# A change to a kernel

A Trainium2 kernel in Tile for eight cores. Each change is traced through the code before it is run; then its result is given, and at the end why.

## The inputs

From the reference program:

~~~python
D_MODEL = 1024
BATCH = 1
SEQ = 1024
DEPTH = 1
EPS = 1e-6
SSM_WIDTH = 512
SSM_GROUP = 16
SSM_GROUPS = SSM_WIDTH // SSM_GROUP
SSM_STATE = 64
DT_MIN = 1e-3
DT_MAX = 1e-1
NSA_HEADS = 8
NSA_KV_HEADS = 2
GQA_RATIO = NSA_HEADS // NSA_KV_HEADS
HEAD_DIM = 64
NSA_WIDTH = NSA_HEADS * HEAD_DIM
KV_WIDTH = NSA_KV_HEADS * HEAD_DIM
CMP_LEN = 32
CMP_STRIDE = 16
CMP_HIDDEN = 256
SLC_LEN = 64
N_SEL = 16
N_LOCAL = 2
WINDOW = 512
Q_BLOCK = 128
BIG = 1e4
REL_BUCKETS = 32
REL_MAX_DIST = 128
D_FF = -(-8 * D_MODEL // (3 * 256)) * 256
IN_SIZES = [SSM_WIDTH, NSA_WIDTH] + [KV_WIDTH] * 6 + [3 * NSA_HEADS, 2 * D_MODEL]
IN_COLS = sum(IN_SIZES)
IN_SPLITS = [int(v) for v in np.cumsum(IN_SIZES)[:-1]]
kernel_name = "hybrid_s5_nsa_gated_block"
~~~

The reference program's inputs, by name, type and shape, before any split over the cores:

~~~text
x: bfloat16 [1, 1024, 1024]
norm_mix_g: bfloat16 [1, 1024]
w_in: bfloat16 [1, 1024, 3864]
ssm_a_re: bfloat16 [1, 32, 64]
ssm_a_im: bfloat16 [1, 32, 64]
ssm_log_dt: bfloat16 [1, 32]
ssm_b_re: bfloat16 [1, 32, 64, 16]
ssm_b_im: bfloat16 [1, 32, 64, 16]
ssm_c_re: bfloat16 [1, 32, 16, 64]
ssm_c_im: bfloat16 [1, 32, 16, 64]
ssm_d: bfloat16 [1, 512]
ssm_w_glu: bfloat16 [1, 512, 512]
w_up_ssm: bfloat16 [1, 512, 1024]
cmp_pos_k: bfloat16 [1, 32, 64]
cmp_pos_v: bfloat16 [1, 32, 64]
cmp_w1_k: bfloat16 [1, 2048, 256]
cmp_w2_k: bfloat16 [1, 256, 64]
cmp_w1_v: bfloat16 [1, 2048, 256]
cmp_w2_v: bfloat16 [1, 256, 64]
rel_bias: bfloat16 [32, 8]
w_up_nsa: bfloat16 [1, 512, 1024]
w_out: bfloat16 [1, 1024, 1024]
norm_ffn_g: bfloat16 [1, 1024]
w_ffn_gate: bfloat16 [1, 1024, 2816]
w_ffn_up: bfloat16 [1, 1024, 2816]
w_ffn_down: bfloat16 [1, 2816, 1024]
norm_final_g: bfloat16 [1024]
~~~

## The kernel

This version passes the check below. Parts that the changes do not touch are left out, as marked.

~~~python
import math
import numpy as np
import ml_dtypes
import concourse.bass as bass
from concourse import mybir
BF = mybir.dt.bfloat16
F32 = mybir.dt.float32
AF = mybir.ActivationFunctionType
OP = mybir.AluOpType
AX = mybir.AxisListType
NEG = -1e30
TWO_PI = 2.0 * math.pi
MAGIC = 12582912.0
EPS = 1e-6
GROUPS = [list(range(8))]
SBUF_BYTES = 207 * 1024
S5_BYTES = 52 * 1024
def input_shard_spec():
    a = ("core_a", "core_b", "hbm")
    return {
        "x": (None, a, None),
        "ssm_a_re": (None, a, None),
# ... lines 23 to 32 left out
    }
def _bucket(d):
    n = np.maximum(d, 0)
    nf = np.maximum(n, 1).astype(np.float32)
    large = 16 + (np.log(nf / np.float32(16)) / np.float32(math.log(128 / 16)) * np.float32(16)).astype(np.int32)
    large = np.minimum(large, 31)
    return np.where(n < 16, n, large)
def _onehot(d):
    oh = np.zeros((33, d.size), np.float32)
    b = _bucket(d)
    ok = d >= 0
    oh[b[ok], np.nonzero(ok)[0]] += 1.0
    oh[31, ok] -= 1.0
    oh[32, ~ok] = 1.0
    return oh
def _bf(a):
    return np.ascontiguousarray(a).astype(ml_dtypes.bfloat16)
def kernel(tc, ins, outs):
    nc = tc.nc
    V, S, P, T, D = nc.vector, nc.scalar, nc.gpsimd, nc.tensor, nc.sync
# ... lines 53 to 79 left out
    with (
        tc.sbuf_pool(name="all", bufs=1) as kp,
        tc.tile_pool(name="dram", bufs=1, space=bass.MemoryType.DRAM) as dp,
        tc.psum_pool(name="psb", bufs=2) as pb,
        tc.psum_pool(name="pss", bufs=4) as pss,
    ):
        def big(nm):
            return pb.tile([128, 1024], F32, name=nm, tag="big")
        def sm(nm, dt=F32):
            return pss.tile([128, 512 if dt == F32 else 1024], dt, name=nm, tag="sm")
        plan = {"phase": 0.0, "s5": 0.0}
        arenas = {"main": (0, SBUF_BYTES - S5_BYTES, []), "s5": (SBUF_BYTES - S5_BYTES, SBUF_BYTES, [])}
        def room(shape, dt, arena="main"):
            lo_, hi_, tiles = arenas[arena]
            n = int(np.prod(shape[1:])) * (4 if dt == F32 else 2)
            n = (n + 31) // 32 * 32
            at = lo_
            for lo, hi in sorted((o, o + s_) for o, s_, e_ in tiles if e_ >= plan["s5" if arena == "s5" else "phase"]) + [(hi_, hi_)]:
                if lo - at >= n:
                    return at, n
                at = max(at, hi)
            return None, n
        def sb(shape, dt, nm, end=9, arena="main"):
            off, n = room(shape, dt, arena)
            assert off is not None, (nm, n, plan["phase"])
            arenas[arena][2].append((off, n, end))
            return kp.tile(shape, dt, name=nm, offset=off, tag="at_" + nm, bufs=1)
        def phase(p):
            plan["phase"] = p
        x = sb([128, 1024], BF, "x")
        kk = sb([128, 8, 3, 128], BF, "kk")
        vv = sb([128, 8, 131], BF, "vv")
        qq = sb([128, 8, 128], BF, "qq")
        uq = sb([64, 8, 128], BF, "uq")
        hg = sb([128, 8, 64], BF, "hg")
        z = sb([128, 8, 64], BF, "z")
        oall = sb([128, 8, 64], BF, "oall")
        with tc.collective(replica_groups=GROUPS, shared_outs=[t_[:] for t_ in (kk, vv, qq, uq, hg, z, oall)], sems=7) as cc:
            sems = list(cc.sems)
            def exchange(dst, src, **pattern):
                sem = sems.pop(0)
                inc = cc.remote_dma_broadcast_einops(dst, src, remote_sem=sem, **pattern)
                cc.wait_inc(sem, inc, acquire=[dst])
            def a2a(dst, src, pattern):
                exchange(dst, src, rearrange=pattern)
            chain = []
            def bulk(out, in_, depth=2):
                d_ = D.dma_start(out=out, in_=in_)
                if len(chain) >= depth:
                    tc.add_manual_dep(d_.ins, chain[-depth].ins.name, mybir.DependencyInfo(mybir.DependencyClass.Sync, mybir.DependencyReason.DATA), reason="bulk chain")
                chain.append(d_)
# ... lines 131 to 146 left out
            CC = sb([64, 256], BF, "CC", 3.9)
# ... lines 148 to 157 left out
            wkv = sb([128, 8, 792], BF, "wkv", 0)
# ... lines 159 to 168 left out
            tab = sb([33, 1], BF, "tab", 0)
            V.memset(tab[:], NEG)
            P.dma_start(out=tab[0:32, :], in_=ins["rel_bias"][:, :])
            oht = sb([33, 752], BF, "oht", 0)
            D.dma_start(out=oht[:], in_=d_oh[:, :])
            wq = sb([128, 8, 512], BF, "wq", 0)
            for k in range(0, 8, 4):
                D.dma_start(out=wq[:, k:k + 4], in_=wr[:, k:k + 4, 512:1024])
            post = sb([32, 128], BF, "post", 3.9)
            D.dma_start(out=post[:, 0:64], in_=ins["cmp_pos_k"][0])
            D.dma_start(out=post[:, 64:128], in_=ins["cmp_pos_v"][0])
            dvec = sb([128, 4], BF, "dvec", 3.9)
            for b in range(8):
                D.dma_start(out=dvec[16 * b:16 * b + 16, :], in_=ins["ssm_d"][0].rearrange("(g c) -> c g", g=4))
            wu_ = sb([128, 8, 512], BF, "wu_", 0)
            for k in range(0, 8, 4):
                D.dma_start(out=wu_[:, k:k + 4], in_=wr[:, k:k + 4, 0:512])
# ... lines 186 to 189 left out
            hpi = sb([128, 1], F32, "hpi", 4, arena="s5")
            V.memset(hpi[:], 0.5 * math.pi)
            w2m = sb([128, 8, 192], BF, "w2m", 1)
            P.memset(w2m[:], 0.0)
            vct = sb([128, 2, 64], BF, "vct", 4)
            P.memset(vct[:], 0.0)
            kct = sb([128, 64], BF, "kct", 4)
# ... lines 197 to 199 left out
            fz = sb([128, 128], BF, "fz", 4)
            P.memset(fz[:], 0.0)
            P.memset(fz[32:33, :], NEG)
            Gc = sb([128, 4, 129], BF, "Gc", 4, arena="s5")
            Gs = sb([128, 4, 129], BF, "Gs", 4, arena="s5")
            P.memset(Gc[:, :, 0:1], 0.0)
            P.memset(Gs[:, :, 0:1], 0.0)
            def rstd_of(src, nm, junk):
                ss = sb([128, 1], F32, "ss_" + nm)
                S.activation(junk, src, AF.Square, accum_out=ss[:])
                ms = sb([128, 1], F32, "ms_" + nm)
                V.tensor_scalar(ms[:], ss[:], 1.0 / 1024, EPS, OP.mult, OP.add)
                r = sb([128, 1], F32, "r_" + nm)
                P.tensor_tensor(r[:], ms[:], mhalf[:], OP.pow)
                return r
# ... lines 215 to 224 left out
            gsel = sb([128, 2], F32, "gsel", 1)
            d_gs = nc.inline_tensor(np.concatenate([np.tile(np.array([[1.0, 0.0]], np.float32), (4 * 128, 1)),
                                                    np.tile(np.array([[0.0, 1.0]], np.float32), (4 * 128, 1))]), name="c_gsel")
            pid = D.partition_id()
            D.dma_start(out=gsel[:], in_=d_gs[bass.ds(pid * 128, 128), :])
            wbr = []
            for t in range(4):
                t_ = sb([128, 8, 512], BF, "wbr%d" % t, 4)
                for h in range(2):
                    bulk(t_[:, 4 * h:4 * h + 4], wr[:, 4 * h:4 * h + 4, 1816 + 512 * t:1816 + 512 * t + 512])
                wbr.append(t_)
# ... lines 236 to 238 left out
            wdr = ins["w_ffn_down"][0].rearrange("(m p) n -> p m n", p=128)
            def ffn_tile(shape, nm, end):
                for arena in ("main", "s5"):
                    if (arena == "main" or plan["phase"] > 4) and room(shape, BF, arena)[0] is not None:
                        return sb(shape, BF, nm, end, arena)
                return None
            def ffn_loads():
                for c in range(11):
                    if c not in wgu:
                        t_ = ffn_tile([128, 2, 8, 256], "wgu%d" % c, 6.005 + 0.01 * c)
                        if t_ is None:
                            return
                        wgu[c] = t_
                        bulk(t_[:, 0], wgr[:, :, 256 * c:256 * c + 256])
                        bulk(t_[:, 1], wur[:, :, 256 * c:256 * c + 256])
                for c in range(11):
                    if c not in wdt:
                        t_ = ffn_tile([128, 2, 1024], "wd%d" % c, 6.505 + 0.01 * c)
                        if t_ is None:
                            return
                        wdt[c] = t_
                        bulk(t_[:], wdr[:, 2 * c:2 * c + 2])
            def sf(shape, nm, dt=F32):
                return sb(shape, dt, nm, 4, arena="s5")
            s5v = {}
            def s5_setup():
                are, aim = lam[:, 0:4], lam[:, 4:8]
                sh3 = [128, 4, 16]
                def rnd(dst, src, E=V):
                    k_ = sf(list(dst.shape), "rk%d" % rnd.n)
                    rnd.n += 1
                    E.tensor_scalar(k_[:], src, MAGIC, None, OP.add)
                    E.tensor_scalar(k_[:], k_[:], MAGIC, None, OP.subtract)
                    E.tensor_tensor(dst, src, k_[:], OP.subtract)
# ... lines 273 to 317 left out
                R_ = sf(sh3, "R_", BF)
                I_ = sf(sh3, "I_", BF)
# ... lines 320 to 323 left out
                def cplx(nm, i0, n, a_, b_2, op):
                    o = sf([128, 4, n, 16], nm, BF)
                    sh = [128, 4, n, 16]
                    u1, u2 = (c_[:, 0:64 * n].rearrange("p (g n c) -> p g n c", g=4, n=n) for c_ in cpl)
                    V.tensor_tensor(u1, R_[:, :, i0:i0 + n].unsqueeze(3).to_broadcast(sh), a_[:].unsqueeze(2).to_broadcast(sh), OP.mult)
                    yield
                    V.tensor_tensor(u2, I_[:, :, i0:i0 + n].unsqueeze(3).to_broadcast(sh), b_2[:].unsqueeze(2).to_broadcast(sh), OP.mult)
                    yield
                    V.tensor_tensor(o[:], u1, u2, op)
                    yield
                    return o
                CB = yield from cplx("CB", 8, 8, Cb, Ca, OP.subtract)
# ... lines 336 to 370 left out
                S.activation(angj[:, 1], angj[:, 0], AF.Abs)
                tjs = sf([128, 2, 512], "tjs")
                S.activation(tjs[:, 0], angj[:, 0], AF.Sin, scale=TWO_PI)
                S.activation(tjs[:, 1], angj[:, 1], AF.Sin, scale=-TWO_PI, bias=hpi[:])
                sinT, cosT = tjs[:, 0], tjs[:, 1]
                PB = yield from cplx("PB", 7, 8, bs, bx, OP.add)
                PBx = yield from cplx("PBx", 7, 8, bx, bs, OP.subtract)
                CA = yield from cplx("CA", 0, 16, Ca, Cb, OP.add)
                psp = sm("ps_pt", BF)
                PT = sf([128, 8, 128], "PT", BF)
# ... lines 381 to 396 left out
                MT = sf([128, 4, 128], "MT", BF)
# ... lines 398 to 404 left out
            def s5_run():
                PT, MT, rho, CA, CB, cosT, sinT = (s5v[n] for n in ("PT", "MT", "rho", "CA", "CB", "cosT", "sinT"))
                uqf = uq[:].rearrange("p r t -> p (r t)")
                uqs = uqf.rearrange("p (j s) -> p s j", s=8)
                psU = sm("ps_U")
                for g in range(4):
                    for b in range(8):
                        T.matmul(psU[:, 128 * g:128 * g + 128], wselt[:, g, 112 - 16 * b:240 - 16 * b], uqs[:, 7 - b],
                                 start=(b == 0), stop=(b == 7))
                U = sf([128, 4, 128], "U", BF)
                S.copy(U[:].rearrange("p g j -> p (g j)"), psU[:])
                yield
                psX = big("ps_X")
                for g in range(4):
                    T.matmul(psX[:, 128 * g:128 * g + 128], PT[:, g], U[:, g], start=True, stop=True)
                for g in range(4):
                    T.matmul(psX[:, 512 + 128 * g:512 + 128 * g + 128], PT[:, 4 + g], U[:, g], start=True, stop=True)
                W1 = sf([128, 512], "W1")
                W2 = sf([128, 512], "W2")
                V.tensor_tensor(W1[:], cosT, psX[:, 0:512], OP.mult)
                V.tensor_tensor(W2[:], sinT, psX[:, 512:1024], OP.mult)
                V.tensor_tensor(W1[:], W1[:], W2[:], OP.subtract)
                G = sf([128, 512], "G")
                V.tensor_tensor_scan(G[:], rho[:].rearrange("p g j -> p (g j)"), W1[:], 0.0, OP.mult, OP.add)
                yield
                Gv = G[:].rearrange("p (g j) -> p g j", g=4)
                V.tensor_tensor(Gc[:, :, 1:129], Gv, cosT.rearrange("p (g j) -> p g j", g=4), OP.mult)
                V.tensor_tensor(Gs[:, :, 1:129], Gv, sinT.rearrange("p (g j) -> p g j", g=4), OP.mult)
                psY = sm("ps_Y")
                for g in range(4):
                    o = psY[:, 128 * g:128 * g + 128]
                    T.matmul(o, U[:, g], MT[:, g], start=True, stop=False)
                    T.matmul(o, Gc[:, g, 0:128], CA[:, g, 8:16].rearrange("p n c -> p (n c)"), start=False, stop=False)
                    T.matmul(o, Gs[:, g, 0:128], CB[:, g].rearrange("p n c -> p (n c)"), start=False, stop=True)
                y32 = W2
                S.copy(y32[:], psY[:])
                yield
                y2 = W1
                V.tensor_tensor(y2[:], y32[:], y32[:], OP.mult)
                V.tensor_scalar(y2[:], y2[:], 0.044715, 1.0, OP.mult, OP.add)
                V.tensor_tensor(y2[:], y2[:], y32[:], OP.mult)
                S.activation(y2[:], y2[:], AF.Tanh, scale=math.sqrt(2.0 / math.pi))
                V.tensor_scalar(y32[:], y32[:], 0.5, None, OP.mult)
                zsend = sb([128, 8, 64], BF, "zsend", 4, arena="s5")
                for g in range(4):
                    V.scalar_tensor_tensor(zsend[:, :, 16 * g:16 * g + 16], y2[:, 128 * g:128 * g + 128].rearrange("p (t c) -> p t c", t=8), 1.0,
                                           y32[:, 128 * g:128 * g + 128].rearrange("p (t c) -> p t c", t=8), OP.add, OP.mult)
                a2a(z[:], zsend[:], "R (S j) t f -> S (j t) R f")
            fill = s5_setup()
            def step(n):
                for _ in range(n):
                    if next(fill, "end") == "end":
                        return
            order = tc.manual_schedule(engines={mybir.EngineType.PE, mybir.EngineType.DVE, mybir.EngineType.Activation, mybir.EngineType.Pool})
            order.__enter__()
# ... lines 460 to 469 left out
            hhi = sb([128, 8, 128], BF, "hhi", 4)
            hlo = sb([128, 8, 128], BF, "hlo", 0)
            for hh in range(2):
# ... lines 473 to 475 left out
                V.tensor_tensor(hlo[:, sl], prod[:, sl], hhi[:, sl], OP.subtract)
# ... lines 477 to 493 left out
            step(4)
            pkv1 = sm("ps_kv1")
            pkv2 = sm("ps_kv2")
            for hl, h_ in enumerate((hhi, hlo)):
                for k in range(8):
                    if hl == 0:
                        T.matmul(pkv1[:, 0:512], h_[:, k], wkv[:, k, 0:512], start=(k == 0), stop=False, skip_group_check=True)
                        T.matmul(pkv2[:, 0:280], h_[:, k], wkv[:, k, 512:792], start=(k == 0), stop=False, skip_group_check=True)
                    else:
                        T.matmul(pkv1[:, 256:384], h_[:, k], wkv[:, k, 256:384], start=False, stop=(k == 7), skip_group_check=True)
                        T.matmul(pkv2[:, 0:128], h_[:, k], wkv[:, k, 512:640], start=False, stop=(k == 7), skip_group_check=True)
# ... lines 505 to 510 left out
            vsend = sb([128, 8, 131], BF, "vsend", 0)
# ... lines 512 to 520 left out
            pq = sm("ps_q")
            def q_mm(hl):
                for k in range(8):
                    T.matmul(pq[:], (hhi, hlo)[hl][:, k], wq[:, k], start=(hl == 0 and k == 0), stop=(hl == 1 and k == 7))
            q_mm(0)
            ksend = sb([128, 8, 3, 128], BF, "ksend", 0)
            for g in range(2):
                psk = sm("ps_kt%d" % g, BF)
                for t in range(3):
                    T.transpose(psk[:, 128 * t:128 * t + 128], kx[t][:, g], ident)
                ksv = ksend[:, 4 * g:4 * g + 4].rearrange("p r t f -> p r (t f)")
                e_ = V.tensor_copy if g == 0 else S.copy
                e_(ksv, psk[:, 0:384].unsqueeze(1).to_broadcast([128, 4, 384]))
            a2a(kk[:], ksend[:], "R p S t f -> S p R t f")
            psr = big("ps_tab")
            T.matmul(psr[0:1, 0:368], tab[:], oht[:, 0:368], start=True, stop=True)
            T.matmul(psr[0:1, 512:896], tab[:], oht[:, 368:752], start=True, stop=True)
            rows = sb([1, 752], BF, "rows", 0)
            S.copy(rows[:, 0:368], psr[0:1, 0:368])
            S.copy(rows[:, 368:752], psr[0:1, 512:896])
            drow = dp.tile([1, 752], BF, name="drow")
            D.dma_start(out=drow[:], in_=rows[:])
            hk = sb([128, 256], BF, "hk", 4)
            dra = drow[:]
            D.dma_start(out=hk[:], in_=bass.AP(dra.tensor, dra.offset + 368, [[1, 128], [1, 256]]))
            D.dma_start(out=fz[0:16, :], in_=bass.AP(dra.tensor, dra.offset, [[16, 16], [1, 128]]))
            q_mm(1)
            step(4)
# ... lines 549 to 553 left out
            pu = sm("ps_u")
            for k in range(8):
                T.matmul(pu[:], hhi[:, k], wu_[:, k], start=(k == 0), stop=(k == 7))
# ... lines 557 to 564 left out
            step(2)
# ... lines 566 to 570 left out
            usend = sb([64, 8, 128], BF, "usend", 0)
            psutv = psut[0:64, :].rearrange("p (s t) -> p s t", s=8)
            V.tensor_copy(usend[:, 0:4], psutv[:, 0:4])
            S.copy(usend[:, 4:8], psutv[:, 4:8])
            a2a(uq[:], usend[:], "R p S f -> S p R f")
            psp_ = sm("ps_pos", BF)
# ... lines 577 to 579 left out
            step(4)
# ... lines 581 to 601 left out
            step(1000)
# ... lines 603 to 618 left out
            gT = sb([128, 4, 512], BF, "gT", 5)
            def branch_gate(qd):
                pg = sm("pg")
                for k in range(8):
                    T.matmul(pg[:], hhi[:, k], wbr[qd][:, k], start=(k == 0), stop=(k == 7))
                S.activation(gT[:, qd], pg[:], AF.Tanh, scale=r05[:])
            qsw = sb([128, 8, 128], BF, "qsw", 4)
# ... lines 626 to 631 left out
            run = s5_run()
            osend = sb([128, 8, 64], BF, "osend", 4)
            sums = sb([128, 8, 3], F32, "sums", 4)
            mx = sb([128, 8, 3], F32, "mx", 4)
            obuf = sb([128, 8, 192], F32, "obuf", 4)
            eP = [sb([128, 1024], BF, "eP%d" % b, 4) for b in range(3)]
            pTs = [sb([128, 1024], BF, "pTs%d" % b, 4) for b in range(3)]
            eC = sb([128, 8, 64], BF, "eC", 4)
            pCT = sb([128, 4, 128], BF, "pCT", 4)
            st = {}
            def scores(ps, i, t, j0):
                for b0 in range(j0, i + 1, 4):
                    b1 = min(b0 + 4, i + 1)
                    o = ps[:, 128 * (b0 - j0):128 * (b1 - j0)]
                    mms = [(o, qq[:, i], kk[:, b0:b1, t]), (o, qsw[:, i], kk[:, b0:b1, t])]
                    for j in range(b0, b1):
                        oj = ps[:, 128 * (j - j0):128 * (j - j0) + 128]
                        if j == i - 1 and j + 1 < b1:
                            mms.append((ps[:, 128 * (j - j0):128 * (j - j0) + 256], jmat, hk[:, 0:256]))
                        elif j == i - 1:
                            mms.append((oj, jmat, hk[:, 0:128]))
                        elif j == i and j == b0:
                            mms.append((oj, jmat, hk[:, 128:256]))
                        if t == 1 and i - j == 4:
                            mms.append((oj, jmat, h4))
                    for e, (o_, a, b) in enumerate(mms):
                        T.matmul(o_, a, b, start=(e == 0), stop=(e == len(mms) - 1), skip_group_check=True)
            def stage1(u, i, t):
                j0 = 0 if t == 0 else max(0, i - 4)
                n = i + 1 - j0
                ps = big("pS")
                scores(ps, i, t, j0)
                V.tensor_reduce(mx[:, i, t:t + 1], ps[:, 0:128 * n], axis=AX.X, op=OP.max, negate=True)
                e_ = eP[u % 3]
                S.activation(e_[:, 0:128 * n], ps[:, 0:128 * n], AF.Exp, bias=mx[:, i, t:t + 1], accum_out=sums[:, i, t:t + 1])
                st[i, t] = (e_, j0, n)
            def stage2(u, i, t):
                e_, j0, n = st.pop((i, t))
                pt = sm("pT", BF)
                for e in range(n):
                    T.transpose(pt[:, 128 * e:128 * e + 128], e_[:, 128 * e:128 * e + 128], ident)
                pT_ = pTs[u % 3]
                if t == 0:
                    S.copy(pT_[:, 0:128 * n], pt[:, 0:128 * n])
                    st[i, "o"] = sm("pO")
                else:
                    V.tensor_copy(pT_[:, 0:128 * n], pt[:, 0:128 * n])
                pO = st[i, "o"]
                for e in range(n):
                    T.matmul(pO[:, 64 * t:64 * t + 64], pT_[:, 128 * e:128 * e + 128], vv[:, j0 + e, 64 * t:64 * t + 64], start=(e == 0), stop=(e == n - 1))
                if t == 1:
                    T.matmul(pO[:, 128:192], pCT[:, i // 2], vct[:, i % 2], start=True, stop=True)
                    S.copy(obuf[:, i], pO[:, 0:192])
            def combine(i0):
                sl = sums[:, i0:i0 + 4]
                V.tensor_scalar(sl, sl, 1e-30, None, OP.max)
                V.reciprocal(sl, sl)
                V.tensor_tensor(sl, sl, gat[:, i0:i0 + 4], OP.mult)
                ob = obuf[:, i0:i0 + 4].rearrange("p i (t c) -> p i t c", t=3)
                V.tensor_tensor(ob, ob, sl.unsqueeze(3).to_broadcast([128, 4, 3, 64]), OP.mult)
                V.tensor_tensor(ob[:, :, 0], ob[:, :, 0], ob[:, :, 1], OP.add)
                V.tensor_tensor(osend[:, i0:i0 + 4], ob[:, :, 0], ob[:, :, 2], OP.add)
            units = [(i, t) for i in range(7, -1, -1) for t in range(2)]
            next(run)
            for u_, un in enumerate(units):
                stage1(u_, *un)
                if u_ == 1:
                    hgd = sb([128, 8, 2, 64], BF, "hgd", 1)
                    V.tensor_copy(hgd[:], hg[:].unsqueeze(2).to_broadcast([128, 8, 2, 64]))
                    psk2 = sm("ps_kc")
                    for r in range(8):
                        T.matmul(psk2[:, 0:64], w2m[:, r, 0:128], hg[:, r], start=(r == 0), stop=(r == 7))
                    for r in range(8):
                        T.matmul(psk2[:, 64:128], hgd[:, r].rearrange("p a n -> p (a n)"), w2m[:, r, 128:192], start=(r == 0), stop=(r == 7))
                    kch = sb([128, 64], BF, "kch", 4)
                    V.tensor_copy(kch[:, 0:63], psk2[:, 0:63])
                    V.tensor_copy(kct[0:64, 0:63], kch[0:64, 0:63])
                    V.tensor_tensor(kct[64:128, 0:63], psk2[64:128, 0:63], kch[64:128, 0:63], OP.subtract)
                    V.tensor_copy(vct[0:64, 0], psk2[0:64, 64:128])
                    V.tensor_copy(vct[64:128, 1], psk2[64:128, 64:128])
                    pc = sm("pC")
                    for i in range(8):
                        o = pc[:, 64 * i:64 * i + 64]
                        T.matmul(o, qq[:, i], kct[:], start=True, stop=False)
                        T.matmul(o, qsw[:, i], kct[:], start=False, stop=False)
                        T.matmul(o, fz[:], selc[:, 56 - 8 * i:120 - 8 * i], start=False, stop=True)
                    V.tensor_reduce(mx[:, :, 2], pc[:].rearrange("p (i n) -> p i n", i=8), axis=AX.X, op=OP.max, negate=True)
                    V.tensor_scalar(mx[:, :, 2], mx[:, :, 2], 1e20, None, OP.min)
                    for i in range(8):
                        S.activation(eC[:, i], pc[:, 64 * i:64 * i + 64], AF.Exp, bias=mx[:, i, 2:3], accum_out=sums[:, i, 2:3])
                    ptc = sm("pTc", BF)
                    for i in range(4):
                        T.transpose(ptc[:, 128 * i:128 * i + 128], eC[:, 2 * i:2 * i + 2].rearrange("p a n -> p (a n)"), ident)
                    V.tensor_copy(pCT[:].rearrange("p a n -> p (a n)"), ptc[:, 0:512])
                if u_ > 0:
                    stage2(u_ - 1, *units[u_ - 1])
                if u_ < 8:
                    next(run, None)
                if u_ == 8:
                    combine(4)
                if u_ in (2, 4, 6, 8):
                    branch_gate(u_ // 2 - 1)
            stage2(len(units) - 1, *units[-1])
            combine(0)
            a2a(oall[:], osend[:], "R p S f -> S p R f")
            order.__exit__(None, None, None)
            ffn_loads()
        phase(5)
        def tok_t(src, nm):
            p_ = sm("pt_" + nm, BF)
            o = sb([128, 4, 128], BF, nm, 9)
            for k in range(4):
                T.transpose(p_[:, 128 * k:128 * k + 128], src[:, 128 * k:128 * k + 128], ident)
            V.tensor_copy(o[:].rearrange("p k t -> p (k t)"), p_[:, 0:512])
            return o
# ... lines 747 to 782 left out
        D.dma_start(out=gffn[:], in_=ins["norm_ffn_g"][0].rearrange("(p k) -> p k", k=8))
        gfin = sb([128, 1024], BF, "gfin", 9)
        D.dma_start(out=gfin[:], in_=bass.AP(ins["norm_final_g"], 0, [[0, 128], [1, 1024]]))
# ... lines 786 to 794 left out
        for hh in range(2):
# ... lines 796 to 835 left out
        D.dma_start(out=outs[0][0].rearrange("(r p) f -> p r f", p=128), in_=fin[:])
~~~

## The check

Each version is built for the chip and then run in the instruction-level simulator with its race detector on. The run must end, and the outputs must be finite and agree with the reference within bounds. A version can fail by a data race, a semaphore race, a deadlock, NaN or inf, wrong values, a read of memory that it has not written, or a refusal by the build. The simulator fills memory that was never written with NaN and refuses most reads of bytes that still belong to an earlier tile. Tile gives a tile its slot at its first write; tiles of one tag take their slots in the order in which the code first writes them, while other ready work may be reordered; a deadlock over slots is found when the kernel is built.

## Change 1, to the kernel above

~~~diff
--- before.py
+++ after.py
@@ -122,9 +122,13 @@
                 cc.wait_inc(sem, inc, acquire=[dst])
             def a2a(dst, src, pattern):
                 exchange(dst, src, rearrange=pattern)
+            order = tc.manual_schedule(engines={mybir.EngineType.PE, mybir.EngineType.DVE, mybir.EngineType.Activation, mybir.EngineType.Pool, mybir.EngineType.SP})
+            order.__enter__()
             chain = []
-            def bulk(out, in_, depth=2):
+            def bulk(out, in_, depth=2, after=None):
                 d_ = D.dma_start(out=out, in_=in_)
+                if after is not None:
+                    tc.add_manual_dep(d_.ins, after.ins.name, mybir.DependencyInfo(mybir.DependencyClass.Sync, mybir.DependencyReason.DATA), reason="bulk start")
                 if len(chain) >= depth:
                     tc.add_manual_dep(d_.ins, chain[-depth].ins.name, mybir.DependencyInfo(mybir.DependencyClass.Sync, mybir.DependencyReason.DATA), reason="bulk chain")
                 chain.append(d_)
@@ -174,22 +178,20 @@
             wq = sb([128, 8, 512], BF, "wq", 0)
             for k in range(0, 8, 4):
                 D.dma_start(out=wq[:, k:k + 4], in_=wr[:, k:k + 4, 512:1024])
+            wu_ = sb([128, 8, 512], BF, "wu_", 0)
+            for k in range(0, 8, 4):
+                D.dma_start(out=wu_[:, k:k + 4], in_=wr[:, k:k + 4, 0:512])
             post = sb([32, 128], BF, "post", 3.9)
             D.dma_start(out=post[:, 0:64], in_=ins["cmp_pos_k"][0])
             D.dma_start(out=post[:, 64:128], in_=ins["cmp_pos_v"][0])
             dvec = sb([128, 4], BF, "dvec", 3.9)
-            for b in range(8):
-                D.dma_start(out=dvec[16 * b:16 * b + 16, :], in_=ins["ssm_d"][0].rearrange("(g c) -> c g", g=4))
-            wu_ = sb([128, 8, 512], BF, "wu_", 0)
-            for k in range(0, 8, 4):
-                D.dma_start(out=wu_[:, k:k + 4], in_=wr[:, k:k + 4, 0:512])
             mhalf = sb([128, 1], F32, "mhalf")
             V.memset(mhalf[:], -0.5)
             warm = sb([128, 1], F32, "warm")
             S.activation(warm[:], mhalf[:], AF.Exp)
             hpi = sb([128, 1], F32, "hpi", 4, arena="s5")
             V.memset(hpi[:], 0.5 * math.pi)
-            w2m = sb([128, 8, 192], BF, "w2m", 1)
+            w2m = sb([128, 8, 192], BF, "w2m", 4)
             P.memset(w2m[:], 0.0)
             vct = sb([128, 2, 64], BF, "vct", 4)
             P.memset(vct[:], 0.0)
@@ -222,17 +224,13 @@
             w2r = sb([128, 4, 64], BF, "w2r", 1)
             for t, nm in enumerate(["cmp_w2_k", "cmp_w2_v"]):
                 D.dma_start(out=w2r[64 * t:64 * t + 64], in_=ins[nm][0].rearrange("(r h) d -> h r d", h=64))
+            for b in range(8):
+                D.dma_start(out=dvec[16 * b:16 * b + 16, :], in_=ins["ssm_d"][0].rearrange("(g c) -> c g", g=4))
             gsel = sb([128, 2], F32, "gsel", 1)
             d_gs = nc.inline_tensor(np.concatenate([np.tile(np.array([[1.0, 0.0]], np.float32), (4 * 128, 1)),
                                                     np.tile(np.array([[0.0, 1.0]], np.float32), (4 * 128, 1))]), name="c_gsel")
             pid = D.partition_id()
             D.dma_start(out=gsel[:], in_=d_gs[bass.ds(pid * 128, 128), :])
-            wbr = []
-            for t in range(4):
-                t_ = sb([128, 8, 512], BF, "wbr%d" % t, 4)
-                for h in range(2):
-                    bulk(t_[:, 4 * h:4 * h + 4], wr[:, 4 * h:4 * h + 4, 1816 + 512 * t:1816 + 512 * t + 512])
-                wbr.append(t_)
             wgu, wdt = {}, {}
             wgr = ins["w_ffn_gate"][0].rearrange("(p k) n -> p k n", k=8)
             wur = ins["w_ffn_up"][0].rearrange("(p k) n -> p k n", k=8)
@@ -321,6 +319,12 @@
                 V.tensor_tensor(I_[:], mg[:], sn[:, 0].rearrange("p (g n) -> p g n", g=4), OP.mult)
                 yield
                 cpl = [sf([128, 1024], "cpl%d" % b, BF) for b in range(2)]
+                S.activation(angj[:, 1], angj[:, 0], AF.Abs)
+                tjs = sf([128, 2, 512], "tjs")
+                S.activation(tjs[:, 0], angj[:, 0], AF.Sin, scale=TWO_PI)
+                S.activation(tjs[:, 1], angj[:, 1], AF.Sin, scale=-TWO_PI, bias=hpi[:])
+                sinT, cosT = tjs[:, 0], tjs[:, 1]
+                yield
                 def cplx(nm, i0, n, a_, b_2, op):
                     o = sf([128, 4, n, 16], nm, BF)
                     sh = [128, 4, n, 16]
@@ -368,11 +372,6 @@
                 V.tensor_tensor(bs[:], tb[0][:], tb[1][:], OP.add)
                 V.tensor_tensor(bx[:], tb[2][:], tb[3][:], OP.subtract)
                 yield
-                S.activation(angj[:, 1], angj[:, 0], AF.Abs)
-                tjs = sf([128, 2, 512], "tjs")
-                S.activation(tjs[:, 0], angj[:, 0], AF.Sin, scale=TWO_PI)
-                S.activation(tjs[:, 1], angj[:, 1], AF.Sin, scale=-TWO_PI, bias=hpi[:])
-                sinT, cosT = tjs[:, 0], tjs[:, 1]
                 PB = yield from cplx("PB", 7, 8, bs, bx, OP.add)
                 PBx = yield from cplx("PBx", 7, 8, bx, bs, OP.subtract)
                 CA = yield from cplx("CA", 0, 16, Ca, Cb, OP.add)
@@ -414,22 +413,24 @@
                 U = sf([128, 4, 128], "U", BF)
                 S.copy(U[:].rearrange("p g j -> p (g j)"), psU[:])
                 yield
-                psX = big("ps_X")
+                psX0 = sm("ps_X0")
+                psX1 = sm("ps_X1")
                 for g in range(4):
-                    T.matmul(psX[:, 128 * g:128 * g + 128], PT[:, g], U[:, g], start=True, stop=True)
+                    T.matmul(psX0[:, 128 * g:128 * g + 128], PT[:, g], U[:, g], start=True, stop=True)
                 for g in range(4):
-                    T.matmul(psX[:, 512 + 128 * g:512 + 128 * g + 128], PT[:, 4 + g], U[:, g], start=True, stop=True)
+                    T.matmul(psX1[:, 128 * g:128 * g + 128], PT[:, 4 + g], U[:, g], start=True, stop=True)
                 W1 = sf([128, 512], "W1")
                 W2 = sf([128, 512], "W2")
-                V.tensor_tensor(W1[:], cosT, psX[:, 0:512], OP.mult)
-                V.tensor_tensor(W2[:], sinT, psX[:, 512:1024], OP.mult)
+                V.tensor_tensor(W1[:], cosT, psX0[:], OP.mult)
+                V.tensor_tensor(W2[:], sinT, psX1[:], OP.mult)
                 V.tensor_tensor(W1[:], W1[:], W2[:], OP.subtract)
                 G = sf([128, 512], "G")
                 V.tensor_tensor_scan(G[:], rho[:].rearrange("p g j -> p (g j)"), W1[:], 0.0, OP.mult, OP.add)
                 yield
                 Gv = G[:].rearrange("p (g j) -> p g j", g=4)
-                V.tensor_tensor(Gc[:, :, 1:129], Gv, cosT.rearrange("p (g j) -> p g j", g=4), OP.mult)
-                V.tensor_tensor(Gs[:, :, 1:129], Gv, sinT.rearrange("p (g j) -> p g j", g=4), OP.mult)
+                P.tensor_tensor(Gc[:, :, 1:129], Gv, cosT.rearrange("p (g j) -> p g j", g=4), OP.mult)
+                P.tensor_tensor(Gs[:, :, 1:129], Gv, sinT.rearrange("p (g j) -> p g j", g=4), OP.mult)
+                yield
                 psY = sm("ps_Y")
                 for g in range(4):
                     o = psY[:, 128 * g:128 * g + 128]
@@ -450,13 +451,14 @@
                     V.scalar_tensor_tensor(zsend[:, :, 16 * g:16 * g + 16], y2[:, 128 * g:128 * g + 128].rearrange("p (t c) -> p t c", t=8), 1.0,
                                            y32[:, 128 * g:128 * g + 128].rearrange("p (t c) -> p t c", t=8), OP.add, OP.mult)
                 a2a(z[:], zsend[:], "R (S j) t f -> S (j t) R f")
-            fill = s5_setup()
+            def s5_all():
+                yield from s5_setup()
+                yield from s5_run()
+            fill = s5_all()
             def step(n):
                 for _ in range(n):
                     if next(fill, "end") == "end":
                         return
-            order = tc.manual_schedule(engines={mybir.EngineType.PE, mybir.EngineType.DVE, mybir.EngineType.Activation, mybir.EngineType.Pool})
-            order.__enter__()
             xn = sb([128, 1024], BF, "xn")
             xv = x[:].rearrange("t (p k) -> t k p", k=8)
             gmb = gmix[:].unsqueeze(2).to_broadcast([128, 8, 128])
@@ -473,6 +475,8 @@
                 sl = slice(4 * hh, 4 * hh + 4)
                 V.tensor_tensor(prod[:, sl], psv[:, sl], gmb[:, sl], OP.mult)
                 S.copy(hhi[:, sl], prod[:, sl])
+            for hh in range(2):
+                sl = slice(4 * hh, 4 * hh + 4)
                 V.tensor_tensor(hlo[:, sl], prod[:, sl], hhi[:, sl], OP.subtract)
             ms1 = sb([128, 1], F32, "ms1")
             V.tensor_scalar(ms1[:], ss1[:], 1.0 / 1024, EPS, OP.mult, OP.add)
@@ -491,23 +495,48 @@
             V.tensor_copy(Ca[:].rearrange("p g c -> p (g c)"), psa[:, 64:128])
             V.tensor_scalar(Ca[64:128].rearrange("p g c -> p (g c)"), psa[64:128, 64:128], -1.0, None, OP.mult)
             V.tensor_scalar(Cb[:].rearrange("p g c -> p (g c)"), psa[:, 128:192], -1.0, None, OP.mult)
-            step(4)
+            step(3)
             pkv1 = sm("ps_kv1")
             pkv2 = sm("ps_kv2")
-            for hl, h_ in enumerate((hhi, hlo)):
-                for k in range(8):
-                    if hl == 0:
-                        T.matmul(pkv1[:, 0:512], h_[:, k], wkv[:, k, 0:512], start=(k == 0), stop=False, skip_group_check=True)
-                        T.matmul(pkv2[:, 0:280], h_[:, k], wkv[:, k, 512:792], start=(k == 0), stop=False, skip_group_check=True)
-                    else:
-                        T.matmul(pkv1[:, 256:384], h_[:, k], wkv[:, k, 256:384], start=False, stop=(k == 7), skip_group_check=True)
-                        T.matmul(pkv2[:, 0:128], h_[:, k], wkv[:, k, 512:640], start=False, stop=(k == 7), skip_group_check=True)
+            for k in range(8):
+                T.matmul(pkv1[:, 0:512], hhi[:, k], wkv[:, k, 0:512], start=(k == 0), stop=False, skip_group_check=True)
+                T.matmul(pkv2[:, 0:280], hhi[:, k], wkv[:, k, 512:792], start=(k == 0), stop=False, skip_group_check=True)
+                T.matmul(pkv1[:, 256:384], hlo[:, k], wkv[:, k, 256:384], start=False, stop=(k == 7), skip_group_check=True)
+                T.matmul(pkv2[:, 0:128], hlo[:, k], wkv[:, k, 512:640], start=False, stop=(k == 7), skip_group_check=True)
+            psr = big("ps_tab")
+            T.matmul(psr[0:1, 0:368], tab[:], oht[:, 0:368], start=True, stop=True)
+            T.matmul(psr[0:1, 512:896], tab[:], oht[:, 368:752], start=True, stop=True)
             kx = [sb([128, 2, 128], BF, "kx%d" % t, 0) for t in range(3)]
             for t, pp, o_ in ((0, pkv1, 256), (1, pkv2, 0)):
                 src = pp[:, o_:o_ + 128].rearrange("p (g c) -> p g c", g=2)
                 V.tensor_scalar(kx[t][:, :, 0:64], src, r1[:], None, OP.mult)
                 V.scalar_tensor_tensor(kx[t][:, :, 64:128], src, r1[:], kx[t][:, :, 0:64], OP.mult, OP.subtract)
             S.activation(kx[2][:].rearrange("p g (t c) -> p t g c", t=2), pkv1[:, 0:256].rearrange("p (t g c) -> p t g c", t=2, g=2), AF.Copy, scale=r1[:])
+            rows = sb([1, 752], BF, "rows", 0)
+            S.copy(rows[:, 0:368], psr[0:1, 0:368])
+            S.copy(rows[:, 368:752], psr[0:1, 512:896])
+            drow = dp.tile([1, 752], BF, name="drow")
+            D.dma_start(out=drow[:], in_=rows[:])
+            hk = sb([128, 256], BF, "hk", 4)
+            dra = drow[:]
+            D.dma_start(out=hk[:], in_=bass.AP(dra.tensor, dra.offset + 368, [[1, 128], [1, 256]]))
+            D.dma_start(out=fz[0:16, :], in_=bass.AP(dra.tensor, dra.offset, [[16, 16], [1, 128]]))
+            pq = sm("ps_q")
+            def q_mm(ks):
+                for k in ks:
+                    for hl in range(2):
+                        T.matmul(pq[:], (hhi, hlo)[hl][:, k], wq[:, k], start=(hl == 0 and k == 0), stop=(hl == 1 and k == 7))
+            q_mm(range(4))
+            ksend = sb([128, 8, 3, 128], BF, "ksend", 0)
+            for g in range(2):
+                psk = sm("ps_kt%d" % g, BF)
+                for t in range(3):
+                    T.transpose(psk[:, 128 * t:128 * t + 128], kx[t][:, g], ident)
+                ksv = ksend[:, 4 * g:4 * g + 4].rearrange("p r t f -> p r (t f)")
+                e_ = V.tensor_copy if g == 0 else S.copy
+                e_(ksv, psk[:, 0:384].unsqueeze(1).to_broadcast([128, 4, 384]))
+            a2a(kk[:], ksend[:], "R p S t f -> S p R t f")
+            q_mm(range(4, 8))
             vsend = sb([128, 8, 131], BF, "vsend", 0)
             for t, pp, o_ in ((0, pkv1, 384), (1, pkv2, 128)):
                 src = pp[:, o_:o_ + 128].rearrange("p (g c) -> p g c", g=2).unsqueeze(2).to_broadcast([128, 2, 4, 64])
@@ -518,42 +547,11 @@
                     S.activation(dst, src, AF.Copy, scale=r1[:])
             V.tensor_scalar(vsend[:, :, 128:131], pkv2[:, 256:280].rearrange("p (s c) -> p s c", s=8), r1[:], None, OP.mult)
             a2a(vv[:], vsend[:], "R p S f -> S p R f")
-            pq = sm("ps_q")
-            def q_mm(hl):
-                for k in range(8):
-                    T.matmul(pq[:], (hhi, hlo)[hl][:, k], wq[:, k], start=(hl == 0 and k == 0), stop=(hl == 1 and k == 7))
-            q_mm(0)
-            ksend = sb([128, 8, 3, 128], BF, "ksend", 0)
-            for g in range(2):
-                psk = sm("ps_kt%d" % g, BF)
-                for t in range(3):
-                    T.transpose(psk[:, 128 * t:128 * t + 128], kx[t][:, g], ident)
-                ksv = ksend[:, 4 * g:4 * g + 4].rearrange("p r t f -> p r (t f)")
-                e_ = V.tensor_copy if g == 0 else S.copy
-                e_(ksv, psk[:, 0:384].unsqueeze(1).to_broadcast([128, 4, 384]))
-            a2a(kk[:], ksend[:], "R p S t f -> S p R t f")
-            psr = big("ps_tab")
-            T.matmul(psr[0:1, 0:368], tab[:], oht[:, 0:368], start=True, stop=True)
-            T.matmul(psr[0:1, 512:896], tab[:], oht[:, 368:752], start=True, stop=True)
-            rows = sb([1, 752], BF, "rows", 0)
-            S.copy(rows[:, 0:368], psr[0:1, 0:368])
-            S.copy(rows[:, 368:752], psr[0:1, 512:896])
-            drow = dp.tile([1, 752], BF, name="drow")
-            D.dma_start(out=drow[:], in_=rows[:])
-            hk = sb([128, 256], BF, "hk", 4)
-            dra = drow[:]
-            D.dma_start(out=hk[:], in_=bass.AP(dra.tensor, dra.offset + 368, [[1, 128], [1, 256]]))
-            D.dma_start(out=fz[0:16, :], in_=bass.AP(dra.tensor, dra.offset, [[16, 16], [1, 128]]))
-            q_mm(1)
-            step(4)
             V.tensor_scalar(r8[:], r1[:], 0.125, None, OP.mult)
             qx = sb([128, 8, 2, 64], BF, "qx", 0)
             pqv = pq[:].rearrange("p (h c) -> p h c", h=8)
             V.tensor_scalar(qx[:, :, 0], pqv, r8[:], None, OP.mult)
             V.scalar_tensor_tensor(qx[:, :, 1], pqv, r8[:], qx[:, :, 0], OP.mult, OP.subtract)
-            pu = sm("ps_u")
-            for k in range(8):
-                T.matmul(pu[:], hhi[:, k], wu_[:, k], start=(k == 0), stop=(k == 7))
             psq = sm("ps_qt", BF)
             for h in range(8):
                 T.transpose(psq[:, 128 * h:128 * h + 128], qx[:, h].rearrange("p a c -> p (a c)"), ident)
@@ -562,6 +560,9 @@
             V.tensor_copy(qsend[:, 0:4], psqv[:, 0:4])
             S.copy(qsend[:, 4:8], psqv[:, 4:8])
             a2a(qq[:], qsend[:], "R p S f -> S p R f")
+            pu = sm("ps_u")
+            for k in range(8):
+                T.matmul(pu[:], hhi[:, k], wu_[:, k], start=(k == 0), stop=(k == 7))
             step(2)
             ux = sb([128, 512], BF, "ux", 0)
             V.tensor_scalar(ux[:], pu[:], r1[:], None, OP.mult)
@@ -571,13 +572,18 @@
             usend = sb([64, 8, 128], BF, "usend", 0)
             psutv = psut[0:64, :].rearrange("p (s t) -> p s t", s=8)
             V.tensor_copy(usend[:, 0:4], psutv[:, 0:4])
-            S.copy(usend[:, 4:8], psutv[:, 4:8])
+            u_last = S.copy(usend[:, 4:8], psutv[:, 4:8])
             a2a(uq[:], usend[:], "R p S f -> S p R f")
+            wbr = []
+            for t in range(4):
+                t_ = sb([128, 8, 512], BF, "wbr%d" % t, 4)
+                for h in range(2):
+                    bulk(t_[:, 4 * h:4 * h + 4], wr[:, 4 * h:4 * h + 4, 1816 + 512 * t:1816 + 512 * t + 512], after=u_last if t == 0 else None)
+                wbr.append(t_)
             psp_ = sm("ps_pos", BF)
             T.transpose(psp_[:, 0:32], post[:], ident[0:32, 0:32])
             posT = sb([128, 32], BF, "posT", 1)
             V.tensor_copy(posT[:], psp_[:, 0:32])
-            step(4)
             phase(1)
             psh = sm("ps_hb")
             for l in range(32):
@@ -599,7 +605,6 @@
             hs = sb([128, 64], BF, "hs", 1)
             V.scalar_tensor_tensor(hs[:], hy[:], 1.0, hx[:], OP.add, OP.mult)
             exchange(hg[:], hs[:], repeat="R p f -> S p R f")
-            step(1000)
             for g in range(2):
                 S.activation(w2m[0:64, 4 * g:4 * g + 4, 0:64], w2r[0:64], AF.Copy, scale=gsel[0:64, g:g + 1])
                 S.activation(w2m[0:64, 4 * g:4 * g + 4, 64:128], w2r[0:64], AF.Copy, scale=gsel[0:64, g:g + 1])
@@ -629,7 +634,6 @@
             S.activation(gat[:, :, 2:3], vv[:, :, 128:129], AF.Tanh, scale=0.5)
             S.activation(gat[:, :, 0:2], vv[:, :, 129:131], AF.Tanh, scale=0.5)
             V.tensor_scalar(gat[:], gat[:], 0.5, 0.5, OP.mult, OP.add)
-            run = s5_run()
             osend = sb([128, 8, 64], BF, "osend", 4)
             sums = sb([128, 8, 3], F32, "sums", 4)
             mx = sb([128, 8, 3], F32, "mx", 4)
@@ -662,26 +666,25 @@
                 ps = big("pS")
                 scores(ps, i, t, j0)
                 V.tensor_reduce(mx[:, i, t:t + 1], ps[:, 0:128 * n], axis=AX.X, op=OP.max, negate=True)
-                e_ = eP[u % 3]
-                S.activation(e_[:, 0:128 * n], ps[:, 0:128 * n], AF.Exp, bias=mx[:, i, t:t + 1], accum_out=sums[:, i, t:t + 1])
-                st[i, t] = (e_, j0, n)
-            def stage2(u, i, t):
-                e_, j0, n = st.pop((i, t))
+                st[u] = (ps, j0, n)
+            def exps(u, i, t):
+                ps, j0, n = st[u]
+                S.activation(eP[u % 3][:, 0:128 * n], ps[:, 0:128 * n], AF.Exp, bias=mx[:, i, t:t + 1], accum_out=sums[:, i, t:t + 1])
+            def flip(u, i, t):
+                ps, j0, n = st[u]
                 pt = sm("pT", BF)
                 for e in range(n):
-                    T.transpose(pt[:, 128 * e:128 * e + 128], e_[:, 128 * e:128 * e + 128], ident)
-                pT_ = pTs[u % 3]
+                    T.transpose(pt[:, 128 * e:128 * e + 128], eP[u % 3][:, 128 * e:128 * e + 128], ident)
+                (S.copy if t == 0 else V.tensor_copy)(pTs[u % 3][:, 0:128 * n], pt[:, 0:128 * n])
+            def pv(u, i, t):
+                ps, j0, n = st.pop(u)
                 if t == 0:
-                    S.copy(pT_[:, 0:128 * n], pt[:, 0:128 * n])
                     st[i, "o"] = sm("pO")
-                else:
-                    V.tensor_copy(pT_[:, 0:128 * n], pt[:, 0:128 * n])
                 pO = st[i, "o"]
                 for e in range(n):
-                    T.matmul(pO[:, 64 * t:64 * t + 64], pT_[:, 128 * e:128 * e + 128], vv[:, j0 + e, 64 * t:64 * t + 64], start=(e == 0), stop=(e == n - 1))
+                    T.matmul(pO[:, 64 * t:64 * t + 64], pTs[u % 3][:, 128 * e:128 * e + 128], vv[:, j0 + e, 64 * t:64 * t + 64], start=(e == 0), stop=(e == n - 1))
                 if t == 1:
-                    T.matmul(pO[:, 128:192], pCT[:, i // 2], vct[:, i % 2], start=True, stop=True)
-                    S.copy(obuf[:, i], pO[:, 0:192])
+                    S.copy(obuf[:, i, 0:128], pO[:, 0:128])
             def combine(i0):
                 sl = sums[:, i0:i0 + 4]
                 V.tensor_scalar(sl, sl, 1e-30, None, OP.max)
@@ -691,48 +694,63 @@
                 V.tensor_tensor(ob, ob, sl.unsqueeze(3).to_broadcast([128, 4, 3, 64]), OP.mult)
                 V.tensor_tensor(ob[:, :, 0], ob[:, :, 0], ob[:, :, 1], OP.add)
                 V.tensor_tensor(osend[:, i0:i0 + 4], ob[:, :, 0], ob[:, :, 2], OP.add)
+            def cmp_branch():
+                hgd = sb([128, 8, 2, 64], BF, "hgd", 4)
+                V.tensor_copy(hgd[:], hg[:].unsqueeze(2).to_broadcast([128, 8, 2, 64]))
+                psk2 = sm("ps_kc")
+                for r in range(8):
+                    T.matmul(psk2[:, 0:64], w2m[:, r, 0:128], hg[:, r], start=(r == 0), stop=(r == 7))
+                for r in range(8):
+                    T.matmul(psk2[:, 64:128], hgd[:, r].rearrange("p a n -> p (a n)"), w2m[:, r, 128:192], start=(r == 0), stop=(r == 7))
+                kch = sb([128, 64], BF, "kch", 4)
+                V.tensor_copy(kch[:, 0:63], psk2[:, 0:63])
+                V.tensor_copy(kct[0:64, 0:63], kch[0:64, 0:63])
+                V.tensor_tensor(kct[64:128, 0:63], psk2[64:128, 0:63], kch[64:128, 0:63], OP.subtract)
+                V.tensor_copy(vct[0:64, 0], psk2[0:64, 64:128])
+                V.tensor_copy(vct[64:128, 1], psk2[64:128, 64:128])
+                yield
+                pc = sm("pC")
+                for i in range(8):
+                    o = pc[:, 64 * i:64 * i + 64]
+                    T.matmul(o, qq[:, i], kct[:], start=True, stop=False)
+                    T.matmul(o, qsw[:, i], kct[:], start=False, stop=False)
+                    T.matmul(o, fz[:], selc[:, 56 - 8 * i:120 - 8 * i], start=False, stop=True)
+                V.tensor_reduce(mx[:, :, 2], pc[:].rearrange("p (i n) -> p i n", i=8), axis=AX.X, op=OP.max, negate=True)
+                V.tensor_scalar(mx[:, :, 2], mx[:, :, 2], 1e20, None, OP.min)
+                for i in range(8):
+                    S.activation(eC[:, i], pc[:, 64 * i:64 * i + 64], AF.Exp, bias=mx[:, i, 2:3], accum_out=sums[:, i, 2:3])
+                yield
+                ptc = sm("pTc", BF)
+                for i in range(4):
+                    T.transpose(ptc[:, 128 * i:128 * i + 128], eC[:, 2 * i:2 * i + 2].rearrange("p a n -> p (a n)"), ident)
+                V.tensor_copy(pCT[:].rearrange("p a n -> p (a n)"), ptc[:, 0:512])
+                yield
+                poc = sm("pOc")
+                for i in range(8):
+                    T.matmul(poc[:, 64 * i:64 * i + 64], pCT[:, i // 2], vct[:, i % 2], start=True, stop=True)
+                S.copy(obuf[:, :, 128:192], poc[:].rearrange("p (i c) -> p i c", i=8))
+                yield
             units = [(i, t) for i in range(7, -1, -1) for t in range(2)]
-            next(run)
-            for u_, un in enumerate(units):
-                stage1(u_, *un)
-                if u_ == 1:
-                    hgd = sb([128, 8, 2, 64], BF, "hgd", 1)
-                    V.tensor_copy(hgd[:], hg[:].unsqueeze(2).to_broadcast([128, 8, 2, 64]))
-                    psk2 = sm("ps_kc")
-                    for r in range(8):
-                        T.matmul(psk2[:, 0:64], w2m[:, r, 0:128], hg[:, r], start=(r == 0), stop=(r == 7))
-                    for r in range(8):
-                        T.matmul(psk2[:, 64:128], hgd[:, r].rearrange("p a n -> p (a n)"), w2m[:, r, 128:192], start=(r == 0), stop=(r == 7))
-                    kch = sb([128, 64], BF, "kch", 4)
-                    V.tensor_copy(kch[:, 0:63], psk2[:, 0:63])
-                    V.tensor_copy(kct[0:64, 0:63], kch[0:64, 0:63])
-                    V.tensor_tensor(kct[64:128, 0:63], psk2[64:128, 0:63], kch[64:128, 0:63], OP.subtract)
-                    V.tensor_copy(vct[0:64, 0], psk2[0:64, 64:128])
-                    V.tensor_copy(vct[64:128, 1], psk2[64:128, 64:128])
-                    pc = sm("pC")
-                    for i in range(8):
-                        o = pc[:, 64 * i:64 * i + 64]
-                        T.matmul(o, qq[:, i], kct[:], start=True, stop=False)
-                        T.matmul(o, qsw[:, i], kct[:], start=False, stop=False)
-                        T.matmul(o, fz[:], selc[:, 56 - 8 * i:120 - 8 * i], start=False, stop=True)
-                    V.tensor_reduce(mx[:, :, 2], pc[:].rearrange("p (i n) -> p i n", i=8), axis=AX.X, op=OP.max, negate=True)
-                    V.tensor_scalar(mx[:, :, 2], mx[:, :, 2], 1e20, None, OP.min)
-                    for i in range(8):
-                        S.activation(eC[:, i], pc[:, 64 * i:64 * i + 64], AF.Exp, bias=mx[:, i, 2:3], accum_out=sums[:, i, 2:3])
-                    ptc = sm("pTc", BF)
-                    for i in range(4):
-                        T.transpose(ptc[:, 128 * i:128 * i + 128], eC[:, 2 * i:2 * i + 2].rearrange("p a n -> p (a n)"), ident)
-                    V.tensor_copy(pCT[:].rearrange("p a n -> p (a n)"), ptc[:, 0:512])
-                if u_ > 0:
-                    stage2(u_ - 1, *units[u_ - 1])
-                if u_ < 8:
-                    next(run, None)
-                if u_ == 8:
+            cmpb = cmp_branch()
+            nu = len(units)
+            for u in range(nu + 2):
+                if u < nu:
+                    stage1(u, *units[u])
+                if 0 <= u - 1 < nu:
+                    flip(u - 1, *units[u - 1])
+                if u < nu:
+                    exps(u, *units[u])
+                if u >= 2:
+                    pv(u - 2, *units[u - 2])
+                step(2 if u < 8 else 1)
+                if u in (5, 7, 9, 11):
+                    next(cmpb, None)
+                if u in (11, 13, 15, 17):
+                    branch_gate((u - 11) // 2)
+                if u == 12:
                     combine(4)
-                if u_ in (2, 4, 6, 8):
-                    branch_gate(u_ // 2 - 1)
-            stage2(len(units) - 1, *units[-1])
             combine(0)
+            step(1000)
             a2a(oall[:], osend[:], "R p S f -> S p R f")
             order.__exit__(None, None, None)
             ffn_loads()
~~~

### Trace

**1. Hunks.**
- `order` opens before `chain` and adds SP. `bulk` gains `after`.
- The `wu_` loads move up and the `dvec` loads move down. `w2m` end goes 1→4. `wbr` moves after the `uq` exchange.
- The `tjs` sines move ahead of `cplx` (arena "s5").
- `psX` (tag big) becomes `psX0`, `psX1` (tag sm). `Gc`/`Gs` products move to Pool, with one more yield.
- `fill` chains setup and run.
- The `hlo` subtraction gets its own loop. `step(4)` becomes `step(3)`.
- `pkv1/2` matmuls interleave. `psr`, `rows`, `drow`, `hk` move up. `q_mm` takes k ranges, and the kk exchange now precedes vv. `pu` follows the qq exchange.
- One `step(4)` after `q_mm(1)`, one after `posT`, and `step(1000)` before attention go away.
- Attention splits into `stage1/exps/flip/pv`, `cmp_branch` becomes a generator, `step(1000)` moves to the end.

**2. Does SP in program order close a cycle?** Every data dependency points to an earlier line. `u_last = S.copy(usend[:, 4:8], ...)` stands before the first `bulk(... after=u_last ...)`. `chain[-depth]` is also earlier. The SP queue reaches `drow <- rows` after the loads of `oht` and `wq`; `rows` needs `psr`, which needs `tab`, `oht`, both issued before. The `hk` and `fz` reads of `drow` follow its write. Only a wait for a slot release can point forward, so slots are the place to look.

**3. PSUM tag sm, projection part (4 slots).** First writes run `ps_kv1`, `ps_kv2`, `ps_q`, `ps_kt0`, `ps_kt1`. Both kv tiles now stay live until `vsend`, which comes after `ksend`, and `pq` until `qx`. Is `ps_kt1` a fifth live tile? `ps_kt0` is read only by `e_(ksv, psk...)` on DVE with g=0, before `ps_kt1` is written. Three are held and one is free again, so the free pool can serve `ps_kt1`. That is exactly four, with no spare. A fill tile held across `step(3)` would break it. The printed setup makes its sm tile `ps_pt` only after four `cplx` calls of three yields each, far beyond three steps; other setup lines are left out.
Next, `vsend` releases both kv tiles, `qx` releases `pq`, then `ps_qt` and `ps_u` fit.

**4. Accumulation in the kv banks.** For k=0, `pkv1[:, 0:512]` with start=True clears the bank's bits and writes 512 columns; `pkv1[:, 256:384]` from `hlo` follows with start=False and adds. k=3 adds both. At k=7 the `hlo` matmul ends with stop. `pkv2` does the same over 280 columns, with 0:128 inside. The Trainium skill's PSUM page says a matmul without the first flag adds where the bit is set. `psr` goes to tag big, so its start clears neither bank. `pq` starts once, at hl=0, k=0, and stops at hl=1, k=7: sixteen matmuls over `range(4)` and `range(4, 8)`. The sums agree with the old ones up to order.

**5. Exchanges.** `sems=7`, popped by kk, vv, qq, uq, hg, z, oall: seven pops. z's now comes inside a `step`, still before `a2a(oall...)`, since `step(1000)` precedes that line. `order` is the same on all cores, so the pairing holds.

**6. Attention loop, nu=16, u=0..17.**
- u=0: `stage1(0)` fills a big slot, `exps(0)` writes `eP[0]`.
- u=1: `stage1(1)` takes the other big slot, `flip(0)` reads `eP[0]` into `pTs[0]`, `exps(1)` writes `eP[1]`.
- u=2: `stage1(2)` reuses slot 0, whose last reader was `exps(0)`. `flip(1)` fills `pTs[1]`, `pv(0)` opens `pO`.
- u=3: `pv(1)` finishes i=7 and copies `obuf[:, 7, 0:128]`.
- u=9: `pv(7)` copies i=4.
- u=16: `flip(15)`; u=17: `pv(15)`, then `branch_gate(3)`.

`eP[u % 3]` is rewritten at u+3, after its `flip` at u+1. `pTs` of unit u is written at u+1, read at u+2 and rewritten at u+4. `st.pop(u)` happens once, at u+2, after the other readers.

**7. Does `combine(4)` see the third branch?** `next(cmpb)` runs at 5, 7, 9, 11. The first ends after `kct`/`vct`, the second after `eC`, the third after `pCT`, the fourth after `S.copy(obuf[:, :, 128:192], ...)`. `combine(4)` sits at u=12. `sums[:, 4:8, 2]` dates from u=7, `sums` of unit 7 from `exps(7)`. `poc` uses 8×64 = 512 columns, one bank, each group closed in itself. `combine(0)` follows u=17. All 192 columns are written by then.

**8. sm slots in the loop.** `pO` lives from an even iteration's `pv` to the next one's copy. Between are the fill's tiles and one `pT`. `psX0`, `psX1` live together, inside one yield, beside `pO`: three. `psU`, `psY`, `ps_kc`, `pC`, `pTc`, `pOc`, `pg` are each read before the next one opens. `ps_pt` may span yields in left-out lines; with `pO` and one `pT` that makes three.

**9. Pool products.** `P.tensor_tensor(Gc[:, :, 1:129], Gv, cosT...)` takes SBUF `G` and `tjs` and writes SBUF, so GpSimd's bar on PSUM is not met. The column-0 memsets are earlier. `psY` reads columns 0..127 after the added yield.

**10. Moved sines.** `angj[:, 1]`, `tjs`, `hpi` are needed before `cplx`. `hpi` is memset early. The lines that make `angj`, and any change of `plan["s5"]`, are left out; so the earlier 4 KiB `tjs` cannot be summed.

**11. Setup running late.** Setup now runs into attention, reading tiles such as `dvec` (end 3.9) in unseen lines. If an unseen `phase` call reaches 4 before the loop, a loop tile could be planned over those bytes, and its first write would await a later read. `w2m` and `hgd` were raised to 4, which covers their reads at u=5. `CC` and `dvec` were not raised. The printed lines show only `phase(1)` before the loop and `phase(5)` after it, and 1 is below 3.9, so the printed part leaves them held.

**12. Space for `wbr`.** The four 8 KiB tiles move later within phase 0, where nothing is freed; the phase-0 sum keeps its terms. `hgd` adds 2 KiB while the phase-0 weights are gone.

**13. Weighing.** No printed line gives a certain fault. The riskiest new access is `ps_kt1`, written with kv1, kv2 and q still live; the DVE copy of `ps_kt0` into `ksend` closes it. The main residual risk is a slot or overlap cycle from the late setup (D), then a refusal over space. The forecast is a pass, with moderate confidence.

Verdict before the run: it passes the check (chance of passing: 59 in 100).

### Result

The version passed the check.

## Why change 1 passed

A near version deadlocked:

~~~text
concourse.bass_interp.DeadlockException: Deadlock detected!
Tile gfin_1264 (needed by I-1265, InstDMACopy from kernel.py::802) is waiting for a slot of tag 'at_gfin' of pool 'all' (bufs=1); live tiles on the bytes of that tag's free slots: pTs0_562.
Tile eP1_560 (needed by I-597, InstActivation from kernel.py::671) is waiting for a slot of tag 'at_eP1' of pool 'all' (bufs=1); live tiles on the bytes of that tag's free slots: w2m_168.
If tiles on the same bytes must be live at the same time, give one of them other bytes, for example with offset= or a larger ring window.
[cut]
~~~

From that version to this one:

~~~diff
--- before.py
+++ after.py
@@ -186,5 +186,4 @@
             D.dma_start(out=post[:, 64:128], in_=ins["cmp_pos_v"][0])
             dvec = sb([128, 4], BF, "dvec", 3.9)
-            D.dma_start(out=dvec[:].rearrange("(b c) g -> b c g", b=8), in_=bass.AP(ins["ssm_d"], 0, [[0, 8], [1, 16], [16, 4]]))
             mhalf = sb([128, 1], F32, "mhalf")
             V.memset(mhalf[:], -0.5)
@@ -193,5 +192,5 @@
             hpi = sb([128, 1], F32, "hpi", 4, arena="s5")
             V.memset(hpi[:], 0.5 * math.pi)
-            w2m = sb([128, 8, 192], BF, "w2m", 1)
+            w2m = sb([128, 8, 192], BF, "w2m", 4)
             P.memset(w2m[:], 0.0)
             vct = sb([128, 2, 64], BF, "vct", 4)
@@ -226,4 +225,6 @@
             for t, nm in enumerate(["cmp_w2_k", "cmp_w2_v"]):
                 D.dma_start(out=w2r[64 * t:64 * t + 64], in_=ins[nm][0].rearrange("(r h) d -> h r d", h=64))
+            for b in range(8):
+                D.dma_start(out=dvec[16 * b:16 * b + 16, :], in_=ins["ssm_d"][0].rearrange("(g c) -> c g", g=4))
             gsel = sb([128, 2], F32, "gsel", 1)
             d_gs = nc.inline_tensor(np.concatenate([np.tile(np.array([[1.0, 0.0]], np.float32), (4 * 128, 1)),
@@ -695,5 +696,5 @@
                 V.tensor_tensor(osend[:, i0:i0 + 4], ob[:, :, 0], ob[:, :, 2], OP.add)
             def cmp_branch():
-                hgd = sb([128, 8, 2, 64], BF, "hgd", 1)
+                hgd = sb([128, 8, 2, 64], BF, "hgd", 4)
                 V.tensor_copy(hgd[:], hg[:].unsqueeze(2).to_broadcast([128, 8, 2, 64]))
                 psk2 = sm("ps_kc")
~~~

The change most easily breaks over `w2m`, whose reads move from `if u_ == 1:` to `cmp_branch`, first resumed at `if u in (5, 7, 9, 11):`. What keeps it right is `w2m = sb([128, 8, 192], BF, "w2m", 4)`. By the code's rule `e_ >= plan[...]`, `room` keeps these bytes out of later plans until the phase passes 4.

The near version had end 1. Its message says eP1, needed by activation I-597 (likely `exps(1)`), waits on bytes where `w2m` is live. The rest follows from the code: `w2m` is released only after the PE matmuls at u=5. PE is under `manual_schedule`, and `flip(1)` at u=2 stands ahead of them and reads `eP[1]`. So eP1 waits for `w2m`, and `w2m` waits behind eP1's reader. The `gfin` wait on `pTs0` is likely a consequence.

The earlier kernel also had end 1. Its `w2m` matmuls came before `stage2(1)`, the first PE reader of `eP[1]`, so even shared bytes close no cycle there. `hgd` was raised likewise, but the message does not name it. The moved `dvec` loads are not implicated by the message.

On a chip. No chip run of this version is shown, and a pass in the simulator leaves that open.

The trace in hindsight. Step 11 came nearest: it named `w2m`, end 4 and the reads at u=5, but did not trace the PE cycle. It leaned on "only `phase(1)` before the loop", which is true of the printed lines; the near run implies the phase had passed 1 when eP1 was placed, so an unseen call exists.

Step 12 is incomplete: "`hgd` adds 2 KiB" holds only for bytes kept past the old end, since the 2,048-byte `hgd` is in the earlier kernel too and only its end changed. The newly held 3,072 bytes of `w2m` were left out.

Step 13 misplaces the risk: "The riskiest new access is `ps_kt1`". The near run puts it on the bytes of `w2m`, through the late reads in `cmp_branch` and not through "the late setup".

Steps 3, 8 and 10 rested partly on left-out setup lines. The pass settles their doubts over slots and space for this build.

To carry over. When reads of a hand-placed tile move later in an in-order queue, check that its planned end covers them. Check too that no tile placed on its bytes has a reader ahead of those reads in that queue.
